# A change to a kernel

A Trainium2 kernel in Tile. Each change is traced through the code before it is run; then its result is given, and at the end why.

## The inputs

From the reference program:

~~~python
D_MODEL = 1024
BATCH = 1
SEQ = 256
DEPTH = 2
D_MIX = D_MODEL
RET_HEADS = 4
RET_HEAD_DIM = 128
RET_WIDTH = RET_HEADS * RET_HEAD_DIM
RET_CHUNK = 128
GDN_HEADS = 4
GDN_HEAD_DIM = 128
GDN_WIDTH = GDN_HEADS * GDN_HEAD_DIM
GDN_CHUNK = 64
CONV_K = 5
D_FF = 2816
MEM_LEN = 256
XATTN_HEADS = 4
XATTN_HEAD_DIM = D_MODEL // XATTN_HEADS
ROPE_BASE = 10000.0
NORM_EPS = 1e-6
N_SUBLAYERS = 4
IN_COLS = 4 * RET_WIDTH + 4 * GDN_WIDTH + 4 * GDN_HEADS
IN_SPLITS = (RET_WIDTH, 2 * RET_WIDTH, 3 * RET_WIDTH, 4 * RET_WIDTH,
             4 * RET_WIDTH + 3 * GDN_WIDTH, 4 * RET_WIDTH + 4 * GDN_WIDTH,
             4 * RET_WIDTH + 4 * GDN_WIDTH + 2 * GDN_HEADS)
DEPTH_2 = 1
CHUNK = 64
D_MIX_2 = D_MODEL
N_GROUPS = 4
GW = D_MIX_2 // N_GROUPS
HEAD_DIM = 64
N_HEADS_GROUP = GW // HEAD_DIM
ATTN_LEFT_CHUNKS = 8
N_BAND = ATTN_LEFT_CHUNKS + 1
REL_CLIP = 256
ATTN_SCALE = HEAD_DIM ** -0.5
NEG_INF = -1e30
RWKV_W_RANK = 32
RWKV_A_RANK = 32
RWKV_G_RANK = 64
LRU_CONV = 4
def setup_inputs(seed=0):
    out = dict(first_inputs(seed))
    for name, value in second_inputs(seed + 1).items():
        if name != "x":
            out[name + "_2"] = value
    return out
def setup_inputs(seed=0):
    import zlib
    import numpy as np
    out = dict(_drawn_inputs(seed))
    spreads = {}
    factors = {'gdn_norm': 3.545,
     'norm_mix_post_2': 2.952,
     'norm_mlp_pre_2': 2.791,
     'norm_mlp_post_2': 3.252,
     'attn_rel_bias_2': 5.705,
     'hgrn_norm_2': 5.191,
     'rwkv_w2_2': 4.658,
     'rwkv_a0_2': 5.795,
     'rwkv_ln_w_2': 5.56,
     'rwkv_ln_b_2': 25.096,
     'lru_conv_b_2': 28.24,
     'lru_wa_2': 139.944,
     'lru_ba_2': 200.0,
     'lru_bx_2': 200.0,
     'lru_wx_2': 34.208,
     'lru_lambda_2': 25.224,
     'lru_conv_w_2': 8.0}
    for name, (base, spread) in spreads.items():
        noise = np.random.default_rng([zlib.crc32(name.encode()), seed]).standard_normal(out[name].shape)
        drawn = base * np.exp(spread * noise) if base else spread * noise
        out[name] = __import__('jax').numpy.asarray(drawn.astype(out[name].dtype))
    for name, factor in factors.items():
        out[name] = (out[name] * factor).astype(out[name].dtype)
    return out
~~~

## The kernel

This version passes the check below. Parts that the changes do not touch are left out, as marked.

~~~python
import math
from contextlib import ExitStack
import numpy as np
import concourse.bass as bass
import concourse.tile as tile
from concourse import mybir
F32 = mybir.dt.float32
F32R = mybir.dt.float32r
U32 = mybir.dt.uint32
I32 = mybir.dt.int32
AF = mybir.ActivationFunctionType
ALU = mybir.AluOpType
AX = mybir.AxisListType
PSUM = bass.MemoryType.PSUM
EPS = 1e-6
DM = 1024
# ... lines 17 to 33 left out
GGRAM = 2.4
GTOK = 2.4
GDEC = 1.0
GAB = 1.0
GMAT = 1.2
# ... lines 39 to 44 stand in the diff
POOLN = 2
FB = ((0, 3), (1, 0), (1, 3))
W2COLS = [2048, 2176, 1792, 1920, 2304, 2432, 2560, 1024, 1152, 768, 896, 0, 128, 256, 384, 2688, 2816, 2944, 3072, 512, 640]
W2OUT = [0, 1, 6, 7, 2, 3, 4, 5]
def unit_plan():
    plan = {}
    def cols(key, arr, l, n0, nw):
        nk = 1024 // nw
        for u in range(8 // nk):
            plan[key + (u,)] = (arr, l, u * nk * 128, nk, n0, nw)
    def rows(key, arr, l, k0, n):
        for u in range(n):
            plan[key + (u,)] = (arr, l, k0 + u * 128, 1, 0, 1024)
    for l in range(2):
        for s in (1, 2):
            for j, (f0, fw) in enumerate(FBLK):
                cols((f"ffn{s}_gate", l, j), f"ffn{s}_gate", l, f0, fw)
                cols((f"ffn{s}_up", l, j), f"ffn{s}_up", l, f0, fw)
                rows((f"ffn{s}_down", l, j), f"ffn{s}_down", l, f0, fw // 128)
        for j in range(8):
            cols(("w_in", l, j), "w_in", l, j * 512, 512)
# ... lines 66 to 70 left out
    for j in range(5):
        for u in range(4):
            plan["mix2", j, u] = ("w_in_2", 0, u * 256, 2, W2COLS[j * 4:j * 4 + 4], 512)
    plan["mix2v", 0] = ("w_in_2", 0, 0, 8, W2COLS[20:21], 128)
    cols(("mix2t",), "w_in_2", 0, 1280, 512)
    for i, k in enumerate(W2OUT):
        plan["w_out2", i] = ("w_out_2", 0, k * 128, 1, 0, 1024)
# ... lines 78 to 80 left out
    return plan
# ... lines 82 to 88 left out
def pack(inputs):
    g = {k: np.asarray(v) for k, v in inputs.items()}
    a = {k: g[k] for k in ("norm_pre", "norm_post", "mem_norm", "gdn_norm")}
    a["x"], a["mem"] = g["x"][0], g["mem"][0]
    wst = np.empty((len(PLAN), 128, 1024), np.float32)
    for i, (nm, l, k0, nk, n0, nw) in enumerate(PLAN.values()):
        w = g[nm][l, k0:k0 + nk * 128]
# ... lines 96 to 98 left out
    a["wab"] = np.ascontiguousarray(g["w_in"][:, :, 4096:].reshape(2, 8, 128, 16).transpose(0, 2, 1, 3)).reshape(2, 128, 128)
# ... lines 100 to 108 left out
def pack2(g, a):
    n = lambda k: g[k + "_2"][0]
    cols = []
    def add(name, v, w=1):
        PV[name] = (sum(c.shape[1] for c in cols), w)
        v = v.reshape(-1, 128, w).transpose(1, 0, 2)
        cols.append(v.reshape(128, -1))
# ... lines 116 to 127 left out
    a["lora"] = z2[:, :768].copy()
# ... lines 129 to 145 left out
def constants():
# ... lines 147 to 155 left out
    for d in range(2):
        for b in LEVELS:
# ... lines 158 to 160 left out
            lv.append(((i[:, None] // (2 * b) == cm[None] // (2 * b)) & (rowhalf[:, None] == 1 - d)).astype(f))
    c["lvl"] = np.concatenate(lv, 1)
    p = []
    for d in range(2):
        r, cc = (m, t) if d == 0 else (t, m)
        p.append(((t // 2 == m // 2) & (cc < r)).astype(f) - np.eye(128, dtype=f))
# ... lines 167 to 178 left out
    for b in HLEV:
        hm.append((t // (2 * b) == m // (2 * b)) & ((t // b) % 2 == 0) & ((m // b) % 2 == 1))
# ... lines 181 to 184 left out
def interleave(k, main, fill, gain=1.0, gated=False):
    main = k.stream(main, "m")
    credit = 0.0
    for slack in main:
        if gated:
            k.after_main = k.last
        credit += slack * gain
        while credit > 0:
            c = next(fill, None)
            if c is None:
                credit = 0.0
                break
            credit -= c
    k.after_main = None
def rep(t, n):
    return t.rearrange("p (o c) -> p o c", o=1).to_broadcast([128, n, t.shape[1]])
def drain(gen):
    for _ in gen:
        pass
# ... lines 204 to 212 left out
def mixed(main, side, rate):
    t = 0.0
    for c in main:
        yield c
        t += c
        if t > rate:
            t = 0.0
            yield 0.5 * (next(side, None) or 0.0)
def chain(*gens):
    for g in gens:
        yield from g
class K:
    marks = None
    def __init__(self, ctx, tc, A, out):
        self.tc, self.nc, self.A, self.out = tc, tc.nc, A, out
        p = lambda n, b, **k: ctx.enter_context(tc.tile_pool(name=n, bufs=b, **k))
        self.cst = p("cst", 1)
# ... lines 230 to 233 left out
        self.hp = p("hp", HP)
        self.cp = p("cp", CP)
        self.sm = p("sm", 12)
        self.accp = p("acc", 4, space=PSUM)
# ... lines 238 to 249 stand in the diff
        nc.vector.memset(self.one, 1.0)
        self.lnsc = self.tab(1)
        nc.vector.memset(self.lnsc, math.log(128 ** -0.5))
# ... lines 253 to 258 stand in the diff
            if st == "m" and HIGH:
                with self.tc.high_priority(offset=HIGH):
                    c = next(gen, None)
            else:
                c = next(gen, None)
            self.st = old
# ... lines 265 to 270 left out
    def gate(self, ins):
        if self.anchor is not None:
            self.order_after(ins, self.anchor)
    def mark(self, label):
        if self.marks is not None:
            self.marks.append((int(self.nc.get_next_instruction_name()[2:]), label))
    def tab(self, w):
        self.used += w
        assert self.used <= self.tables.shape[1]
        return self.tables[:, self.used - w:self.used]
    def const(self, name, w):
        t = self.tab(w)
        self.gate(self.nc.sync.dma_start(t, self.A[name]))
        return t
# ... lines 285 to 290 stand in the diff
        return self.wp.tile([128, 512], dt, name=name, tag="w")
    def c(self, name, dt=F32):
        return self.cp.tile([128, 512], dt, name=name, tag="c")
# ... lines 294 to 299 stand in the diff
            return self.mbank()
        return self.accp.tile([128, 512], F32, name=name, tag="acc")
    def tbank(self):
        if self.st == "m":
            return self.bank()
        return self.trp.tile([128, 512], F32, name="tr", tag="tr")
    def mbank(self):
        return self.mmp.tile([128, 512], F32, name="mm", tag="mm")
    def bc(self, ap, w):
        return ap.rearrange("(o n) -> o n", o=1).to_broadcast([128, w])
    def bcast(self, ap, name):
        t = self.q(name)
        self.gate(self.nc.sync.dma_start(t, self.bc(ap, DM)))
        return t
    def split(self, raw, h, l, eng=None, scale=None):
        if scale is None:
            a = self.nc.scalar.copy(h, raw)
# ... lines 317 to 322 left out
    def plan(self, key, n):
        self.order += [key + (u,) for u in range(n)]
    def fetch(self):
        key = self.order.pop(0)
        raw = self.raw.tile([128, 1024], F32, name="raw")
        self.nc.sync.dma_start(raw, self.A["wst"][UIDX[key]])
# ... lines 329 to 332 left out
        for i, after in zip(self.split(raw, h, l, self.nc.gpsimd if pooled else None), self.behind or ()):
            if not pooled:
                self.order_after(i, after)
        self.queue.append((key, h, l))
    def units(self, key, n, u0=0):
        r = []
        while len(self.queue) < n + 4 and self.order:
            self.fetch()
        for u in range(n):
            k, h, l = self.queue.pop(0)
            assert k == key + (u0 + u,), (k, key)
            r.append((h, l))
        return r
# ... lines 346 to 353 left out
    def place(self, ins):
        if self.st == "m":
# ... lines 356 to 367 left out
    def newT(self, n=2):
        f = lambda nm: [self.q(nm, F32R).rearrange("p (a b) -> p a b", a=4) for _ in range(n)]
        return f("xh"), f("xl")
    def put(self, ps, T, c0, n, t, scale=None):
# ... lines 372 to 377 left out
    def toT(self, src, T, c0, n, t, scale=None):
        ps = self.tbank()
# ... lines 380 to 384 left out
    def normT(self, src, wb, T, t):
        nc = self.nc
        ss = self.small(2, "ss")
        for g in range(2):
            nc.scalar.activation(self.junk, src[:, g * 512:g * 512 + 512], AF.Square, accum_out=ss[:, g:g + 1])
        s1 = self.small(1, "s1")
        nc.gpsimd.tensor_tensor(out=s1, in0=ss[:, 0:1], in1=ss[:, 1:2], op=ALU.add)
        rs = self.rsqrt(s1, 1.0 / DM, EPS)
        for g in range(2):
            sl = slice(g * 512, g * 512 + 512)
            u = self.w("u")
            nc.vector.scalar_tensor_tensor(out=u, in0=src[:, sl], scalar=rs, in1=wb[:, sl], op0=ALU.mult, op1=ALU.mult)
            self.toT(u, T, g * 4, 4, t)
    def post(self, t, banks, wb, half):
        nc = self.nc
        ss = self.small(2, "ss2")
        for g in range(2):
            nc.scalar.activation(self.junk, banks[g], AF.Square, accum_out=ss[:, g:g + 1])
# ... lines 403 to 405 left out
        rs = self.rsqrt(s1, f / DM, f * EPS)
        for g in range(2):
            d = self.w("pd")
            sl = slice(g * 512, g * 512 + 512)
# ... lines 410 to 418 stand in the diff
            self.mm3(ps[:, :fw], *self.lhs(T, k, t), H[:, sl], L[:, sl], k == 0, k == 7)
            if k % 2 == 1 and k < 7:
                yield 1.3 * fw / 512
            if k == 3 and mid:
                mid()
        use(ps)
        yield 1.3 * fw / 512
    def proj(self, t, T, units, fw=512):
        r = []
        drain(self.proj_g(t, T, units, r.append, fw))
        return r[0]
    def projT_g(self, T, units, c, use, bank=None):
        ps = (bank or self.mbank)()
        for k in range(8):
            H, L = units[k // 2]
            sl = slice((k % 2) * 512 + c * 128, (k % 2) * 512 + (c + 1) * 128)
            self.mm3(ps[:, :256], H[:, sl], L[:, sl], T[0][k // 4][:, k % 4], T[1][k // 4][:, k % 4], k == 0, k == 7)
            if k == 3:
                yield 1.3
        use(ps[:, :256])
        yield 1.3
    def down_g(self, banks, t, T, units, k0, nk, first, last, gouter=False):
        def one(f, g):
            H, L = units[f]
# ... lines 443 to 455 left out
    def out_early(self, key, n, T, wpost, order=range(8)):
        wpost()
        self.obanks = [[self.tbank(), self.tbank()], [self.mbank(), self.mbank()]]
        us = self.units(key, n)
        for f in range(n):
            for t in range(2):
                for g in range(2):
                    H, L = us[f]
# ... lines 464 to 466 left out
    def out_late(self, key, n, T, wpost, after, order=range(8)):
        us = self.units(key, 8 - n, n)
        for t in range(2):
            drain(self.down_g(self.obanks[t], t, T, us, order[n:], 8 - n, False, True, True))
            self.post(t, self.obanks[t], wpost(), False)
            after(t)
    def linear_out_g(self, t, us, T, wpost, after, order=range(8)):
        wpost()
        banks = [self.bank(), self.bank()]
        yield from self.down_g(banks, t, T, us, order, 8, True, True, True)
        self.post(t, banks, wpost(), False)
        after(t)
    def ffn_plan(self, l, s):
        nm = f"ffn{s}"
        for j, (f0, fw) in enumerate(FBLK):
# ... lines 482 to 488 stand in the diff
        accs = [[self.bank() for g in range(2)] for t in range(2)]
        hp = [None]
        def act(t, pg, pu, fw):
            if t == 0:
                hp[0] = self.newT(1)
            s_ = self.w("sg")
            nc.scalar.activation(s_[:, :fw], pg[:, :fw], AF.Silu)
            h = self.w("hf")
            nc.vector.tensor_tensor(out=h[:, :fw], in0=pu[:, :fw], in1=s_[:, :fw], op=ALU.mult)
            self.toT(h, hp[0], 0, fw // 128, t)
            return hp[0]
        for j, (f0, fw) in enumerate(FBLK):
            n = fw // 128
            first, last = j == 0, j == len(FBLK) - 1
# ... lines 503 to 508 stand in the diff
            if first or last:
                g0 = self.proj(0, T, gu, fw)
                uu = self.units((nm + "_up", l, j), n)
                u0 = self.proj(0, T, uu, fw)
                hT = act(0, g0, u0, fw)
                g1 = self.proj(1, T, gu, fw)
                du = self.units((nm + "_down", l, j), n)
                if last:
                    dn(0, hT)
                u1 = self.proj(1, T, uu, fw)
                act(1, g1, u1, fw)
                if last:
                    self.post(0, accs[0], wpost(), True)
                    after(0)
# ... lines 523 to 525 left out
                if last:
                    self.post(1, accs[1], wpost(), True)
                    after(1)
            else:
                g0 = self.proj(0, T, gu, fw)
                g1 = self.proj(1, T, gu, fw)
                uu = self.units((nm + "_up", l, j), n)
                u0 = self.proj(0, T, uu, fw)
                hT = act(0, g0, u0, fw)
                u1 = self.proj(1, T, uu, fw)
                act(1, g1, u1, fw)
                du = self.units((nm + "_down", l, j), n)
                dn(0, hT)
                dn(1, hT)
    def rotary_tables(self):
        nc, A = self.nc, self.A
        pi = self.tab(2).bitcast(I32)
        nc.sync.dma_start(pi, A["positions"])
# ... lines 544 to 550 left out
        for t in range(2):
# ... lines 552 to 559 left out
            sn = self.tab(64)
            nc.scalar.activation(sn, ang, AF.Sin)
            cs = self.tab(64)
# ... lines 563 to 565 left out
            self.sin.append(sn)
            self.cos.append(cs)
    def flip(self, src, name):
        dst = self.q(name, F32R)
        for t in range(2):
            ps = self.bank("tp")
            self.transposes(ps, src[:, t * 512:t * 512 + 512].bitcast(F32), 4)
            self.nc.scalar.copy(dst[:, t * 512:t * 512 + 512], ps)
        return dst
    def tri_inverse(self, Mr, d, out):
        nc = self.nc
        v8 = lambda t: t.rearrange("p (h c) -> p h c", h=8)
        Y = self.q("Y", F32R)
# ... lines 579 to 581 left out
        for li, b in enumerate(LEVELS):
# ... lines 583 to 594 left out
            Y = self.flip(X, "Y")
# ... lines 596 to 602 left out
        P1s = self.cp.tile([128, 1024], F32R, name="P1s", tag="p1s", bufs=2)[:, :576]
        nc.scalar.copy(P1s[b, 64:], P1[b])
        if d:
            nc.scalar.copy(P1s[b, :64], P1[b, :64])
# ... lines 607 to 614 left out
        out.append(Y)
    def solve(self, Yv, Mv, op, R, Rr, w, n):
        nc = self.nc
        S = [slice(h * n, h * n + n) for h in range(4)]
        ps = self.bank("W")
        for h in range(4):
            self.mm(ps[:, S[h]], Yv(h), Rr[:, S[h]])
        nc.scalar.copy(w, ps[:, :4 * n])
        yield 1.2
        for it in range(REFINE):
# ... lines 625 to 628 left out
            nc.vector.tensor_tensor(out=r_, in0=R, in1=ps[:, :4 * n], op=op)
            yield 2.0
            ps = self.bank("dW")
            for h in range(4):
                self.mm(ps[:, S[h]], Yv(h), r_[:, S[h]])
# ... lines 634 to 644 stand in the diff
        tri = self.tri
# ... lines 646 to 653 stand in the diff
        nc.sync.dma_start(par[:, 8:16], self.bc(A["alog"][l], 8))
        nc.sync.dma_start(par[:, 16:24], self.bc(A["lgam"][l], 8))
        nw = self.small(1, "gdnw")
        nc.sync.dma_start(nw, A["gdn_norm"][l].rearrange("(p o) -> p o", o=1))
        nc.vector.tensor_scalar(out=nw, in0=nw, scalar1=0.5, scalar2=None, op0=ALU.mult)
        cw = self.small(60, "cw")
        nc.sync.dma_start(cw, A["conv"][l])
        nega = self.small(8, "nega")
        self.st = "m"
        zz = self.q("zz")
        self.st = "f"
        gs, betas, ngc, egcs, egts, negs = {}, {}, {}, {}, {}, {}
        E = [None, None]
        def z_use(t):
            return lambda ps: self.silu2(zz[:, t * 512:t * 512 + 512], ps)
        def ab():
            v2 = lambda x: x.rearrange("p (t c) -> p t c", t=2)
            pb = lambda x: x.rearrange("p (o c) -> p o c", o=1).to_broadcast([128, 2, 8])
            ps = self.bank("ab")
            for t in range(2):
                for k in range(8):
                    sl = slice(k * 16, k * 16 + 16)
                    self.mm3(ps[:, t * 16:t * 16 + 16], *self.lhs(T, k, t), wabh[:, sl], wabl[:, sl], k == 0, k == 7)
            yield 1.0
            z = self.small(32, "z16")
            p2 = v2(ps[:, :32])
            nc.vector.tensor_tensor(out=v2(z)[:, :, :8], in0=p2[:, :, :8], in1=pb(par[:, :8]), op=ALU.add)
            nc.vector.tensor_scalar(out=v2(z)[:, :, 8:], in0=p2[:, :, 8:], scalar1=-1.0, scalar2=None, op0=ALU.mult)
            e = self.small(32, "e16")
            nc.scalar.activation(e, z, AF.Abs)
            nc.scalar.activation(e, e, AF.Exp, scale=-1.0)
            e = self.log1p_small(e, 32)
            sp = self.small(32, "sp16")
            nc.vector.scalar_tensor_tensor(out=sp, in0=z, scalar=0.0, in1=e, op0=ALU.max, op1=ALU.add)
            g = self.small(16, "g8")
            nc.vector.tensor_tensor(out=v2(g), in0=v2(sp)[:, :, :8], in1=pb(nega), op=ALU.mult)
            b = self.small(16, "beta")
            nc.scalar.activation(v2(b), v2(sp)[:, :, 8:], AF.Exp, scale=-1.0)
            yield 4.0
            ps = self.bank("cum")
            for t in range(2):
                gs[t], betas[t] = g[:, t * 8:t * 8 + 8], b[:, t * 8:t * 8 + 8]
                for d in range(2):
                    c, o = gs[t][:, d * 4:d * 4 + 4], t * 16 + d * 4
                    self.mm(ps[:, o:o + 4], tri[:, d * 128:d * 128 + 128], c)
                    self.mm(ps[:, o + 8:o + 12], tri[:, 256 + d * 128:384 + d * 128], c)
            gc, ng = self.small(16, "ngc"), self.small(16, "negegc")
            nc.vector.tensor_scalar(out=v2(gc), in0=v2(ps[:, :32])[:, :, :8], scalar1=-1.0, scalar2=None, op0=ALU.mult)
            ee = self.small(32, "ee")
            nc.scalar.activation(ee, ps[:, :32], AF.Exp)
            nc.vector.tensor_scalar(out=v2(ng), in0=v2(ee)[:, :, :8], scalar1=-1.0, scalar2=None, op0=ALU.mult)
            for t in range(2):
                ngc[t], negs[t] = gc[:, t * 8:t * 8 + 8], ng[:, t * 8:t * 8 + 8]
                egcs[t], egts[t] = ee[:, t * 16:t * 16 + 8], ee[:, t * 16 + 8:t * 16 + 16]
            yield 1.0
        def decay():
            for d in range(2):
                E[d] = self.q("E")
                for t in range(2):
                    R = self.bank("R")
                    o = E[d][:, t * 512:t * 512 + 512]
                    self.mm(v4(R), self.identr, rep(self.madd[:, d * 128:d * 128 + 128], 4), True, False)
                    for h in H4:
                        c = d * 4 + h
                        self.mm(R[:, S4[h]], gs[t][:, c:c + 1].to_broadcast([128, 128]), tri[:, d * 128:d * 128 + 128], False, h == 3)
                    for h in H4:
                        c = d * 4 + h
                        nc.scalar.activation(o[:, S4[h]], R[:, S4[h]], AF.Exp, bias=ngc[t][:, c:c + 1])
# ... lines 722 to 732 stand in the diff
        def qkv(kinds):
            for kind, blk in kinds:
                us = self.units(("w_in", l, blk), 4)
                tl = self.q("conv")
# ... lines 737 to 739 left out
                for h in H4:
                    def use(ps, h=h):
                        c0 = ((blk - 4) * 4 + h) * 5
                        o = tl[:, h * 256:h * 256 + 256]
                        st = self.h("st")
                        nc.scalar.copy(st, ps)
                        nc.scalar.activation(o, st, AF.Copy, scale=cw[:, c0 + 2:c0 + 3])
                        for i in (0, 1, 3, 4):
# ... lines 748 to 750 left out
                            eng.scalar_tensor_tensor(out=o[:, lo:hi], in0=st[:, lo + d:hi + d], scalar=cw[:, c0 + i:c0 + i + 1],
                                                     in1=o[:, lo:hi], op0=ALU.mult, op1=ALU.add)
                    yield from self.projT_g(T, us, h, use)
# ... lines 754 to 764 left out
                                    self.mm(ssp[kind][:, c:c + 1], sq[:, hh * 256 + t * 128:hh * 256 + t * 128 + 128], self.one)
        nrm = {}
        def norms(kind):
            ssb = self.small(8, "ssb")
# ... lines 769 to 775 stand in the diff
        def ret_vg():
            us = self.units(("w_in", l, 3), 4)
            rg.append(self.q("rg"))
            for t in range(2):
                yield from self.proj_g(t, T, us, lambda ps: self.silu2(rg[0][:, t * 512:t * 512 + 512], ps))
            us = self.units(("w_in", l, 2), 4)
            rv.append(self.q("rv"))
            for t in range(2):
                yield from self.proj_g(t, T, us, lambda ps: nc.scalar.copy(rv[0][:, t * 512:t * 512 + 512], ps))
        def ret_proj():
# ... lines 786 to 789 left out
            def mid():
                while late:
                    late.pop(0)()
            for kind, blk in (("q", 0), ("k", 1)):
                us = self.units(("w_in", l, blk), 4)
                RT[kind] = self.q("rT")
                for t in range(2):
                    def use(ps):
# ... lines 798 to 802 left out
                        def fin(r_=r_, dst=v4(RT[kind])[:, :, t * 128:t * 128 + 128]):
                            tp = self.tbank()
                            self.transposes(tp, r_, 4)
                            nc.scalar.copy(dst, v4(tp))
                        late.append(fin)
                    yield from self.proj_g(t, T, us, use, mid=mid)
            mid()
        mT = []
        def retention():
            self.mark("ret2")
            rel = self.q("rel")
            self.gate(nc.sync.dma_start(rel, A["rel"]))
            PT = []
            for h in H4:
# ... lines 817 to 819 left out
                nc.scalar.activation(d_, rel[:, :512], AF.Copy, scale=par[:, 16 + h:17 + h])
                nc.vector.scalar_tensor_tensor(out=d_, in0=rel[:, 512:], scalar=par[:, 20 + h:21 + h], in1=d_, op0=ALU.mult, op1=ALU.add)
                nc.scalar.activation(d_, d_, AF.Exp, bias=self.lnsc)
                ps = self.mbank()
# ... lines 824 to 827 left out
                PT.append(p_)
                yield 0.9
            mT.append(self.newT())
            for t in range(2):
                ps = self.mbank()
                st = self.small(24, "bst")
                mv = self.small(8, "mv")
                for h in H4:
                    for j in range(2):
                        self.mm(ps[:, S4[h]], PT[h][:, j * 256 + t * 128:j * 256 + t * 128 + 128], rv[0][:, j * 512 + h * 128:j * 512 + h * 128 + 128], j == 0, j == 1)
                    nc.vector.bn_stats(st[:, h * 6:h * 6 + 6], ps[:, S4[h]])
                    nc.vector.bn_aggr(mv[:, h * 2:h * 2 + 2], st[:, h * 6:h * 6 + 6])
                yield 1.7
                mv2 = mv.rearrange("p (h two) -> p h two", two=2)
                rs = self.rsqrt(mv2[:, :, 1], 4.0, 4 * EPS, 4)
                y = self.w("ry")
                for h in H4:
                    nc.vector.tensor_scalar(out=y[:, S4[h]], in0=ps[:, S4[h]], scalar1=mv[:, h * 2:h * 2 + 1], scalar2=rs[:, h:h + 1], op0=ALU.subtract, op1=ALU.mult)
# ... lines 846 to 860 stand in the diff
        Mn, Mr, At, Y, cc = {}, {}, {}, ([], []), []
        kt, vn = [None], [None]
        rnk = self.small(8, "rnk")
        def gram():
# ... lines 865 to 868 left out
            for t in range(2):
                nk = n_[:, t * 4:t * 4 + 4]
                nc.vector.reciprocal(rnk[:, t * 4:t * 4 + 4], nk)
                nc.vector.tensor_scalar(out=rnk[:, t * 4:t * 4 + 4], in0=rnk[:, t * 4:t * 4 + 4], scalar1=0.5, scalar2=None, op0=ALU.mult)
                n2 = self.small(4, "nk2")
                nc.vector.tensor_tensor(out=n2, in0=nk, in1=nk, op=ALU.mult)
                c = self.small(8, "cc")
                for d in range(2):
                    nc.vector.tensor_tensor(out=c[:, d * 4:d * 4 + 4], in0=betas[t][:, d * 4:d * 4 + 4], in1=n2, op=ALU.mult)
                cc.append(c)
            for t in range(2):
# ... lines 880 to 885 left out
                for d in range(2):
                    M = Mn[d][:, ts_]
                    for h in H4:
                        nc.vector.scalar_tensor_tensor(out=M[:, S4[h]], in0=G[:, S4[h]], scalar=cc[t][:, d * 4 + h:d * 4 + h + 1],
# ... lines 890 to 893 left out
        def qk():
            for t in range(2):
# ... lines 896 to 900 left out
                for d in range(2):
                    At[d] = E[d]
                    a_ = e_ = E[d][:, t * 512:t * 512 + 512]
                    for h in H4:
                        nc.vector.scalar_tensor_tensor(out=a_[:, S4[h]], in0=Q[:, S4[h]], scalar=cc[t][:, d * 4 + h:d * 4 + h + 1],
                                                       in1=e_[:, S4[h]], op0=ALU.mult, op1=ALU.mult)
                yield 1.0
        def tok():
            kt[0], vn[0] = self.q("kt"), self.q("vn")
            for t in range(2):
                kp = self.bank("kp")
                sc = self.small(4, "ksc")
                nc.vector.tensor_tensor(out=sc, in0=egts[t][:, t * 4:t * 4 + 4], in1=cc[t][:, t * 4:t * 4 + 4], op=ALU.mult)
# ... lines 914 to 919 left out
                for h in H4:
                    sl = slice(h * 256 + t * 128, h * 256 + t * 128 + 128)
                    self.tr(vp[:, S4[h]], F["v"][:, sl])
                    nc.scalar.activation(vn[0][:, S4[t * 4 + h]], vp[:, S4[h]], AF.Copy, scale=rnk[:, t * 4 + h:t * 4 + h + 1])
# ... lines 924 to 926 left out
        def apply(d, t, R, Rr):
# ... lines 928 to 930 left out
            yield from self.solve(lambda h: Y[d][0][:, sl(h)], lambda h: Mn[d][:, sl(h)], ALU.subtract, R, Rr, W[d][:, t * 512:t * 512 + 512], 128)
        def chunks(d):
# ... lines 933 to 935 left out
            nc.scalar.copy(vr, va)
            yield from apply(d, ta, va, vr)
# ... lines 938 to 941 left out
            nc.scalar.copy(S, ps)
# ... lines 943 to 950 left out
            nc.scalar.copy(rr_, rhs)
# ... lines 952 to 958 left out
            yield from apply(d, tb, rhs, rr_)
        def gdn_out(t):
# ... lines 961 to 969 left out
            for h in H4:
                nc.scalar.activation(self.junk[:, S4[h]], o[:, S4[h]], AF.Square, accum_out=ms[:, h:h + 1])
# ... lines 972 to 981 left out
            self.toT(y, mT[0], 4, 4, t, nw)
            yield 0.5
        interleave(self, gram(), fill, GGRAM)
        self.mark("levels")
        interleave(self, rr(self.tri_inverse(Mr[0], 0, Y[0]), self.tri_inverse(Mr[1], 1, Y[1])), fill, GAIN)
        while not late_ok:
            next(fill)
        self.mark("qk")
        interleave(self, chain(tok(), qk()), fill, GTOK)
        self.mark("chunks")
        interleave(self, rr(chunks(0), chunks(1)), fill, CGAIN, True)
        while not mT:
            next(fill)
        self.mark("gdn out")
        interleave(self, rr(gdn_out(0), gdn_out(1)), fill, CGAIN, True)
        self.mark("rest")
# ... lines 998 to 1035 stand in the diff
            for c in range(4):
                yield from self.projT_g(T, us, c, lambda ps: nc.scalar.activation(QT[j][:, c * 256:c * 256 + 256], ps, AF.Copy, scale=1.0 / 16))
            qdone.add(j)
        def att(t, j):
            while j not in qdone:
                yield 0.7
            sc = self.bank("sc")
            for hh in range(2):
                for c in range(2):
                    self.mm(sc[:, hh * 256:hh * 256 + 256], QT[j][:, (hh * 2 + c) * 256 + t * 128:(hh * 2 + c) * 256 + t * 128 + 128],
                            KT[j][:, (hh * 2 + c) * 256:(hh * 2 + c) * 256 + 256], c == 0, c == 1)
# ... lines 1047 to 1050 left out
            sm = self.small(2, "psum")
            for hh in range(2):
                sl = slice(hh * 256, hh * 256 + 256)
                nc.scalar.activation(p_[:, sl], sc[:, sl], AF.Exp, bias=mx[:, hh:hh + 1], accum_out=sm[:, hh:hh + 1])
            rc = self.small(2, "rc")
            nc.vector.reciprocal(rc, sm)
# ... lines 1057 to 1063 left out
            nc.scalar.copy(pt, tp)
# ... lines 1065 to 1068 left out
            for hh in range(2):
                for dc in range(2):
                    c = hh * 2 + dc
                    for m in range(2):
                        self.mm(op[:, c * 128:c * 128 + 128], V[m][:, j * 512 + c * 128:j * 512 + c * 128 + 128],
# ... lines 1074 to 1080 stand in the diff
        ou = self.units(("xattn_o", l), 8)
        for t in range(2):
            drain(self.linear_out_g(t, ou, oT, wpost, after))
    def mix2_plan(self):
        self.plan(("mix2t",), 4)
        for j in range(5):
            self.plan(("mix2", j), 4)
        self.plan(("mix2v",), 1)
        self.plan(("w_out2",), 8)
# ... lines 1090 to 1107 left out
    def mix2_consts(self):
        nc, A = self.nc, self.A
        self.pv = self.tab(A["pv"].shape[1])
        nc.sync.dma_start(self.pv, A["pv"])
        k = self.k2 = {}
        new = lambda name, w: k.setdefault(name, self.tab(w))
# ... lines 1114 to 1152 left out
    def mix2_tables(self):
# ... lines 1154 to 1159 left out
        nc.sync.dma_start(self.rst, self.A["rst"])
        nc.sync.dma_start(self.lrubd, self.A["lrubd"])
    def mix2(self, T, wpost, after):
        nc, A, k2 = self.nc, self.A, self.k2
# ... lines 1164 to 1168 left out
        V = nc.vector.tensor_tensor
# ... lines 1170 to 1173 left out
        mT = []
        self.st = "m"
# ... lines 1176 to 1185 left out
        self.st = "f"
        IG = self.q("IG")
        def ig_use(t):
            def f(ps):
                nc.scalar.copy(IG[:, t * 256:t * 256 + 256], ps[:, :256])
                self.silu2(IG[:, 512 + t * 256:768 + t * 256], ps[:, 256:512])
            return f
        us = self.units(("mix2t",), 4)
        for t in range(2):
            drain(self.proj_g(t, T, us, ig_use(t)))
# ... lines 1196 to 1198 left out
        def shift(dst, mi):
            def use(ps):
                st = self.h("st")
# ... lines 1202 to 1212 left out
        def block(j):
            if j < 5:
                us = self.units(("mix2", j), 4)
# ... lines 1216 to 1218 left out
            else:
                us = self.units(("mix2v",), 1)
# ... lines 1221 to 1230 left out
        drain(block(0))
# ... lines 1232 to 1408 left out
        def head_stats(src, eps, centred):
            if centred:
                st, mv = self.small(24, "bst"), self.small(8, "mv")
# ... lines 1412 to 1450 left out
        def attention():
# ... lines 1452 to 1457 left out
            for t, hs in ((0, (0, 2, 1, 3)), (1, (0, 2)), (1, (1, 3))):
# ... lines 1459 to 1473 left out
                sm = self.small(4, "asm")
# ... lines 1475 to 1498 left out
        def conv_use(f):
            def use(ps):
                st = self.h("st")
# ... lines 1502 to 1509 left out
        def gelu2(out):
            def use(ps):
# ... lines 1512 to 1553 left out
        def hgrn():
# ... lines 1555 to 1594 left out
            for lv, b in enumerate(HLEV):
# ... lines 1596 to 1600 left out
                if b == 64:
# ... lines 1602 to 1614 left out
                    for o in range(2):
# ... lines 1616 to 1619 left out
                        nc.scalar.copy(A8[:, o * 256:o * 256 + 256], ps[:, :256])
                else:
                    V(out=bl(x_)[:, :, 1], in0=bl(c_)[:, :, 1], in1=ref, op=ALU.subtract)
                ACT(x_, x_, AF.Exp)
                V(out=bl(x_)[:, :, 0], in0=bl(x_)[:, :, 0], in1=bl(k_)[:, :, 0], op=ALU.mult)
# ... lines 1625 to 1629 left out
            for t in range(2):
# ... lines 1631 to 1637 left out
                nc.scalar.copy(o[:, :256], ps[:, :256])
                _, rs = head_stats(o, 16 * EPS, False)
# ... lines 1640 to 1646 left out
                self.putc(ps, mT, 2, 2, t)
                yield 1.0
        def fill_all():
            yield from b1
            yield from block(2)
            hg = self.stream(hgrn(), "h")
            yield from mixed(chain(block(3), block(4), block(5)), hg, HRATE)
            self.mark("m2 side")
            mT.extend(self.newT())
            self.side = True
            yield from rr(self.stream(rr(attention(), lru()), SIDE), hg)
            yield from self.out_early(("w_out2",), 6, mT, wpost, W2OUT)
        fill = fill_all()
        interleave(self, rw_prep(), fill, GAIN2)
        self.mark("m2 mats")
        interleave(self, rw_mats(), fill, GMAT)
        self.mark("m2 levels")
        interleave(self, self.tri_inverse(P["Mr"], 0, YY), fill, GLEV2)
        self.mark("m2 chunks")
        interleave(self, rw_chunks(), fill, G2C, G2G)
        self.mark("m2 out")
        while not mT:
            next(fill)
        interleave(self, rr(rw_out(0), rw_out(1)), fill, G2C, G2G)
        self.mark("m2 rest")
        drain(fill)
        self.mark("w_out2")
        self.out_late(("w_out2",), 6, mT, wpost, after, W2OUT)
# ... lines 1675 to 1678 left out
    def mlp_plan(self):
        for j in range(8):
            self.plan(("mlp1", j), 4)
            self.plan(("mlp2", j), 4)
    def mlp(self, T, wpost, after):
# ... lines 1684 to 1686 left out
        for j in range(8):
            last = j == 7
            if last:
                wpost()
            us = self.units(("mlp1", j), 4)
            hT = self.newT(1)
# ... lines 1693 to 1698 left out
            for t in range(2):
                act(t, self.proj(t, T, us))
            us = self.units(("mlp2", j), 4)
            for t in range(2):
                drain(self.down_g(accs[t], t, hT, us, 0, 4, j == 0, last, last))
                if last:
                    self.post(t, accs[t], wpost(), False)
                    after(t)
    def mixer_tables(self):
        nc = self.nc
# ... lines 1709 to 1715 stand in the diff
        self.lvl = self.const("lvl", 640)
        self.pair = self.const("pair", 256)
        self.rotary_tables()
    def run(self, nsub=10):
        A, nc = self.A, self.nc
# ... lines 1721 to 1734 left out
        norm = lambda l, s, w: self.bcast(A[two[s, w]] if l == 2 else A["norm_" + w][l, s], "w" + w)
        for g in range(2):
            nc.sync.dma_start(self.x[0][:, g * 512:g * 512 + 512], A["x"][:128, g * 512:g * 512 + 512])
        self.anchor = None
        self.ident = self.const("ident", 128)
        wp = norm(*subs[0], "pre")
        self.fetch()
        nc.sync.dma_start(self.x[1], A["x"][128:])
        T = self.newT()
# ... lines 1744 to 1750 stand in the diff
            if (l, s) == (2, 0):
                self.mix2_tables()
            nT = []
            bw = {}
            def po(l=l, s=s, i=i, bw=bw):
# ... lines 1756 to 1760 left out
            if i + 1 < len(subs):
                def after(t, bw=bw, nT=nT, nl=subs[i + 1]):
                    if t == 0:
                        nT.extend(self.newT())
                    self.normT(self.x[t], bw["pre"], nT, t)
                    if t == (nl in FB):
                        self.behind = self.put_
            else:
                def after(t):
                    for g in range(2):
                        nc.sync.dma_start(self.out[t * 128:(t + 1) * 128, g * 512:g * 512 + 512], self.x[t][:, g * 512:g * 512 + 512])
# ... lines 1772 to 1780 stand in the diff
def kernel(**inputs):
    from concourse import bacc
    from concourse.bass_utils import run_bass_kernel_spmd
    arrays = {"in_" + k: np.ascontiguousarray(v) for k, v in pack(inputs).items()}
    nc = bacc.Bacc("TRN2", target_bir_lowering=False, num_devices=1)
    A = {k[3:]: nc.dram_tensor(k, v.shape, mybir.dt.from_np(v.dtype), kind="ExternalInput").ap() for k, v in arrays.items()}
    out = nc.dram_tensor("out", (256, DM), F32, kind="ExternalOutput").ap()
    with tile.TileContext(nc, auto_bufs=True, schedule_with_timeline_sim=True) as tc, ExitStack() as ctx:
        K(ctx, tc, A, out).run()
    r = run_bass_kernel_spmd(nc, [arrays], core_ids=[0])
    return np.asarray(r.results[0]["out"]).reshape(1, 256, DM)
~~~

## The check

Each version is built for the chip and then run in the instruction-level simulator with its race detector on. The run must end, and the outputs must be finite and agree with the reference within bounds. A version can fail by a data race, a semaphore race, a deadlock, NaN or inf, wrong values, a read of memory that it has not written, or a refusal by the build. The simulator fills memory that was never written with NaN and refuses most reads of bytes that still belong to an earlier tile. Tile gives a tile its slot at its first write; tiles of one tag take their slots in the order in which the code first writes them, while other ready work may be reordered; a deadlock over slots is found when the kernel is built. The race detector takes semaphore waits and drains, with what follows from them, as order. Queue order serves between TensorE's matmuls and transposes, except in the row-tile case below; on another engine it does not order a compute instruction's write after an earlier compute instruction's read, whatever the distance. It also counts as data races, when nothing orders them, two engines on one PSUM bank and 32-partition quadrant, reads included; two matmuls from different row tiles of one tiling mode into one bank and quadrant; and two Pool instructions in which different Q7 cores both read or both write the same 16 partitions, the cores being counted from each operand's start partition. A wait on an engine's compute instruction covers its earlier compute instructions. Most reads of SBUF or PSUM bytes last written under another tensor's name are refused, padding included.

## Change 1, to the kernel above

~~~diff
--- before.py
+++ after.py
@@ -39,6 +39,7 @@
 GLEV2 = 1.5
 HP = 2
 WP = 3
+LASTING = ('par', 'gdnw', 'cw', 'nega', 'g8', 'beta', 'ngc', 'negegc', 'ee', 'cc', 'rnk', 'nk2')
 CP = 6
 CPOOL = ""
 POOLED = ("w_in",)
@@ -238,12 +239,13 @@
         self.mmp = p("mmp", 2, space=PSUM)
         self.trp = p("trp", 2, space=PSUM)
         nc = self.nc
-        self.tables, self.used = self.cst.tile([128, 2200], F32, name="tables"), 0
+        self.tables, self.used = self.cst.tile([128, 7700], F32, name="tables"), 0
         self.x = []
         for t in range(2):
-            xt = self.cst.tile([128, DM], F32, name=f"x{t}")
-            self.x.append(xt)
-        self.junk = self.cst.tile([128, 512], mybir.dt.bfloat16, name="junk")
+            self.x.append(self.tab(DM))
+        self.junk = self.tab(256).bitcast(mybir.dt.bfloat16)
+        self.rtile = self.cst.tile([128, 1032], F32R, name="rtile")
+        self.keys = self.tab(2048)
         self.mhalf = self.tab(1)
         nc.vector.memset(self.mhalf, -0.5)
         self.one = self.tab(1)
@@ -253,6 +255,7 @@
         self.order, self.queue, self.nfetch, self.anchor, self.st = [], [], 0, None, "f"
         self.last = self.after_main = self.behind = None
         self.side = False
+        self.lasting = {}
     def stream(self, gen, st):
         while True:
             old, self.st = self.st, st
@@ -285,6 +288,19 @@
     def q(self, name, dt=F32):
         st = "m" if self.st == "m" else "f"
         return self.qp[st].tile([128, 1024], dt, name=name, tag="q" + st)
+    def own(self, name, dt, tag, bufs):
+        return self.cst.tile([128, 1024], dt, name=name, tag=tag, bufs=bufs)
+    def early_mem(self, l):
+        f = lambda nm: [self.own(nm, F32R, "memT", 4).rearrange("p (a b) -> p a b", a=4) for _ in range(2)]
+        mT = f("xh"), f("xl")
+        self.st = "m"
+        wb = self.bcast(self.A["mem_norm"][l], "wmem")
+        srcs = [self.q("mem") for _ in range(2)]
+        self.st = "f"
+        for t in range(2):
+            self.gate(self.nc.sync.dma_start(srcs[t], self.A["mem"][t * 128:(t + 1) * 128]))
+            self.normT(srcs[t], wb, mT, t)
+        return mT
     def w(self, name, dt=F32):
         if self.st in "sh":
             return self.wp.tile([128, 512], dt, name=name, tag="ws", bufs=WS)
@@ -294,6 +310,12 @@
     def h(self, name):
         return self.hp.tile([128, 256], F32, name=name, tag="h")
     def small(self, w, name="small"):
+        if name in LASTING:
+            if name not in self.lasting:
+                self.lasting[name] = [self.tab(2 * w), 0]
+            s = self.lasting[name]
+            s[1] ^= 1
+            return s[0][:, s[1] * w:s[1] * w + w]
         return self.sm.tile([128, w], F32, name=name, tag=f"s{w}{self.st}", bufs=8 if w <= 32 else 2)
     def bank(self, name="bank"):
         if self.st == "s":
@@ -410,9 +432,9 @@
             nc.vector.scalar_tensor_tensor(out=d, in0=banks[g], scalar=rs, in1=wb[:, sl], op0=ALU.mult, op1=ALU.mult)
             xg = self.x[t][:, sl]
             nc.vector.tensor_tensor(out=xg, in0=xg, in1=d, op=ALU.add)
-    def proj_g(self, t, T, units, use, fw=512, mid=None):
+    def proj_g(self, t, T, units, use, fw=512, mid=None, bank=None):
         nk = 1024 // fw
-        ps = self.mbank()
+        ps = (bank or self.mbank)()
         for k in range(8):
             H, L = units[k // nk]
             sl = slice((k % nk) * fw, (k % nk + 1) * fw)
@@ -482,7 +504,7 @@
             self.plan((nm + "_gate", l, j), fw // 128)
             self.plan((nm + "_up", l, j), fw // 128)
             self.plan((nm + "_down", l, j), fw // 128)
-    def ffn(self, l, s, T, wpost, after):
+    def ffn(self, l, s, T, wpost, after, side=None):
         nc = self.nc
         nm = f"ffn{s}"
         self.mark("ffn")
@@ -503,6 +525,8 @@
             gu = self.units((nm + "_gate", l, j), n)
             if j == TBJ and self.tri is None:
                 self.mixer_tables()
+            if j == 4 and side:
+                side()
             dn = lambda t, hT: drain(self.down_g(accs[t], t, hT, du, 0, n, first, last, last))
             if last:
                 wpost()
@@ -634,11 +658,14 @@
             nc.vector.tensor_tensor(out=w, in0=ps[:, :4 * n], in1=w, op=ALU.add)
             yield 1.2
     def mixer_plan(self, l):
-        for b in (7, 5, 3, 2, 4, 6, 0, 1):
+        for j in range(2):
+            self.plan(("xattn_k", l, j), 4)
+        for b in (5, 3, 2, 4, 6, 7, 0, 1):
             self.plan(("w_in", l, b), 4)
         self.plan(("w_out", l), 8)
-    def mixer(self, l, T, wpost, after):
+    def mixer(self, l, T, memT, wpost, after):
         nc, A = self.nc, self.A
+        KT = []
         H4 = range(4)
         S4 = [slice(h * 128, h * 128 + 128) for h in range(8)]
         v4 = lambda t, n=4: t.rearrange("p (h c) -> p h c", h=n)
@@ -646,8 +673,7 @@
         self.mark("ab")
         wab = self.small(128, "wab")
         nc.sync.dma_start(wab, A["wab"][l])
-        wabh = self.sm.tile([128, 128], F32R, name="wabh", bufs=1)
-        wabl = self.sm.tile([128, 128], F32R, name="wabl", bufs=1)
+        wabh, wabl = self.rtile[:, :128], self.rtile[:, 128:256]
         self.split(wab, wabh, wabl)
         par = self.small(24, "par")
         nc.sync.dma_start(par[:, 0:8], self.bc(A["dtb"][l], 8))
@@ -722,11 +748,8 @@
                     yield 2.0
         nc.scalar.activation(nega, par[:, 8:16], AF.Exp)
         nc.vector.tensor_scalar(out=nega, in0=nega, scalar1=-1.0, scalar2=None, op0=ALU.mult)
-        us = self.units(("w_in", l, 7), 4)
-        drain(self.proj_g(0, T, us, z_use(0)))
-        zg = self.proj_g(1, T, us, z_use(1))
-        interleave(self, ab(), zg, GAB)
-        drain(zg)
+        keys = self.mem_keys(l, *memT, KT)
+        interleave(self, ab(), keys, GAB)
         self.mark("qkv")
         F = {}
         ssp = {}
@@ -769,7 +792,8 @@
             nc.vector.tensor_copy(ssb, ssp[kind][:, :8])
             nrm[kind] = self.rsqrt(ssb, 1.0, 4 * EPS, 8)
         qg = qkv((("k", 5),))
-        interleave(self, decay(), qg, GDEC)
+        interleave(self, decay(), chain(keys, qg), GDEC)
+        drain(keys)
         drain(qg)
         norms("k")
         RT, rv, rg = {}, [], []
@@ -846,15 +870,18 @@
                 nc.gpsimd.tensor_tensor(out=y, in0=y, in1=rg[0][:, t * 512:t * 512 + 512], op=ALU.mult)
                 self.toT(y, mT[0], 0, 4, t)
                 yield 0.3
-        late_ok, memT = [], []
+        late_ok, again = [], []
         def fill_all():
             yield from ret_vg()
             yield from qkv((("q", 4), ("v", 6)))
             norms("q")
             late_ok.append(1)
+            us = self.units(("w_in", l, 7), 4)
+            for t in range(2):
+                yield from self.proj_g(t, T, us, z_use(t))
             yield from ret_proj()
             yield from retention()
-            memT.extend(self.mem_norm(l))
+            again.extend(self.mem_norm(l))
             yield from self.out_early(("w_out", l), 4, mT[0], wpost)
         self.mark("gram")
         fill = fill_all()
@@ -998,38 +1025,40 @@
         drain(fill)
         self.mark("w_out")
         self.out_late(("w_out", l), 4, mT[0], wpost, after)
-        return memT
-    def mem_norm(self, l):
+        return again, KT
+    def mem_norm(self, l, mT=None):
         nc, A = self.nc, self.A
         wb = self.bcast(A["mem_norm"][l], "wmem")
-        mT = self.newT()
+        mT = mT or self.newT()
         for t in range(2):
             src = self.q("mem")
             self.gate(nc.sync.dma_start(src, A["mem"][t * 128:(t + 1) * 128]))
             self.normT(src, wb, mT, t)
         return mT
     def xattn_plan(self, l):
-        for n in ("k", 0), ("k", 1), ("v", 0), ("q", 0), ("q", 1), ("v", 1):
+        for n in ("v", 0), ("q", 0), ("q", 1), ("v", 1):
             self.plan((f"xattn_{n[0]}", l, n[1]), 4)
         self.plan(("xattn_o", l), 8)
-    def xattn(self, l, T, mT, wpost, after):
+    def mem_keys(self, l, xh, xl, KT):
+        for j in range(2):
+            KT.append(self.keys[:, j * 1024:(j + 1) * 1024])
+            us = self.units(("xattn_k", l, j), 4)
+            for c in range(4):
+                yield from self.projT_g((xh, xl), us, c, lambda ps: self.nc.scalar.copy(KT[j][:, c * 256:c * 256 + 256], ps))
+    def xattn(self, l, T, mem, wpost, after):
         nc = self.nc
         self.mark("xattn")
+        mT, KT = mem
         self.st = "m"
-        KT = [self.q("KT") for _ in range(2)]
         V = [self.q("V") for _ in range(2)]
         QT = [self.q("QT") for _ in range(2)]
         self.st = "f"
         oT = self.newT()
         done, qdone = set(), set()
-        def kproj(j):
-            us = self.units(("xattn_k", l, j), 4)
-            for c in range(4):
-                yield from self.projT_g(mT, us, c, lambda ps: nc.scalar.copy(KT[j][:, c * 256:c * 256 + 256], ps), self.bank if j == 0 else None)
         def vproj(j):
             us = self.units(("xattn_v", l, j), 4)
             for t in range(2):
-                yield from self.proj_g(t, mT, us, lambda ps: nc.scalar.copy(V[t][:, j * 512:j * 512 + 512], ps))
+                yield from self.proj_g(t, mT, us, lambda ps: nc.scalar.copy(V[t][:, j * 512:j * 512 + 512], ps), bank=self.bank if j == 0 else None)
             done.add(j)
         def qproj(j):
             us = self.units(("xattn_q", l, j), 4)
@@ -1074,7 +1103,7 @@
                                 pt[:, (hh * 2 + m) * 128:(hh * 2 + m) * 128 + 128], m == 0, m == 1)
             self.put(op, oT, j * 4, 4, t)
             yield 0.5
-        fill = chain(kproj(0), kproj(1), vproj(0), qproj(0), qproj(1), vproj(1))
+        fill = chain(vproj(0), qproj(0), qproj(1), vproj(1))
         interleave(self, rr(*(att(t, j) for j in range(2) for t in range(2))), fill, XGAIN)
         drain(fill)
         self.mark("wo")
@@ -1709,7 +1738,7 @@
         self.tri = self.const("tri", 512)
         madd = self.w("madd0")
         nc.sync.dma_start(madd[:, :256], self.A["madd"])
-        rtab = self.cst.tile([128, 384], F32R, name="rtab")
+        rtab = self.rtile[:, 256:640]
         self.identr, self.madd = rtab[:, :128], rtab[:, 128:]
         nc.vector.tensor_copy(self.identr, self.ident)
         nc.vector.tensor_copy(self.madd, madd[:, :256])
@@ -1744,7 +1773,7 @@
         for t in range(2):
             self.normT(self.x[t], wp, T, t)
         self.tri = None
-        kv = None
+        kv, mem = None, []
         for i, (l, s) in enumerate(subs):
             if self.tri is None and s != 3 and (s or l == 2):
                 self.mixer_tables()
@@ -1772,9 +1801,9 @@
             if l == 2:
                 (self.mix2 if s == 0 else self.mlp)(T, po, after)
             elif s == 0 or s == 3:
-                self.ffn(l, 1 if s == 0 else 2, T, po, after)
+                self.ffn(l, 1 if s == 0 else 2, T, po, after, (lambda: mem.append(self.early_mem(l))) if s == 0 else None)
             elif s == 1:
-                kv = self.mixer(l, T, po, after)
+                kv = self.mixer(l, T, mem.pop(), po, after)
             else:
                 self.xattn(l, T, kv, po, after)
             T = nT
~~~

### Trace

1. The hunks, in order:
   - `LASTING` lists twelve `small` names.
   - `tables` grows from 2200 to 7700 columns. `x`, `junk` (bitcast to bf16) and `keys` (2048) become slices of it, and `rtile` [128,1032] F32R is new.
   - `self.lasting` is new, as are `own` and `early_mem`: tag `memT`, 4 buffers of 4096 B, plus three `qm` tiles.
   - `small` takes LASTING names from two alternating table slices.
   - `proj_g` gets `bank`, and `ffn` gets `side` at `j == 4`.
   - `mixer_plan` puts `xattn_k` first and moves block 7 after 6.
   - `wabh`/`wabl` become `rtile` columns 0–255.
   - Z projection leaves the head of the mixer for `fill_all`, and `mem_keys` takes its place.
   - `xattn` loses `kproj` and the two `KT` tiles, and `vproj(0)` uses `self.bank`.
   - `rtab` becomes `rtile[:, 256:640]`, and `run` passes `mem`.

2. Do the table columns suffice for `assert self.used <= self.tables.shape[1]`? New fixed use is 2048 + 256 + 2048 = 4352. The LASTING pairs take par 48, gdnw 2, cw 120, nega 16, g8 32, beta 32, ngc 32, negegc 32, ee 64, cc 16, rnk 16 and nk2 8, which is 418. The old use passed its assertion at 2200 or less. The sum is at most 6970 of 7700, provided left-out lines use none of these names at another width.

3. SBUF space. Tables add 22000 B, old `x` and `junk` give back 9216, `rtile` less `rtab` and the two wab tiles adds 1568, and `memT` adds 16384. Growth is about 30 KB per partition, less the vanished `s60f` tag (8 × 240 B). The buffer counts of `qp`, `raw` and the weight pools are left out, so the total cannot be formed. This stays an open risk, not a finding.

4. Do two alternating slices hold everything alive? `cc` is called for t=0 and t=1. The flip gives slice 1, then slice 0, and both are live until `qk` and `tok`, in different columns. `nk2` is read straight after its write. The others are called once per layer, so layer 0 uses slice 1 and layer 1 uses slice 0. All three thirds of `par` are written by DMA before reads; `nega` is written by the Exp before `ab` reads it. No LASTING value is overwritten while needed in the printed lines.

5. `junk` is 256 fp32 columns seen as 512 bf16. `self.junk[:, S4[h]]` ends at 512, so it is in bounds. It is only a destination of Square. The bytes start on a 4-byte boundary, and keep the tensor name `tables`.

6. `rtile`: `split` writes 0:256 before `ab` reads `wabh[:, sl]`, with k=7 ending at 128. `identr` and `madd` sit at 256:640, written by the two `tensor_copy`. The ranges are disjoint, and each read column has a writer. In layer 1 the split rewrites columns that layer 0's `ab` read; this is write-after-read on one tile, which the dependency tracking orders by a wait.

7. `early_mem` runs inside `ffn` while `accs` holds four `acc` banks. Does it need a fifth? `self.st = "f"` is restored before the loop, so `toT` calls `tbank()` and gets `trp`, not `acc`. The three `qm` tiles (`wmem`, `mem`, `mem`) come when no mixer or xattn tile is live; the passing xattn held six `qm` tiles at once (KT, V, QT), so three fit. The four `memT` tiles fit four slots. Layer 1's four first writes wait only for layer 0's `mem_keys` reads, which are earlier in the code. Does `j == 4` occur? 2816 columns in blocks of at most 512 need at least six, so index 4 is reached and `mem.pop()` finds an entry.

8. Weight queue order against `assert k == key + (u0 + u,)`. The plan is k0, k1, 5, 3, 2, 4, 6, 7, 0, 1, w_out. Consumption:
   - `keys` takes k0 and k1; `chain(keys, qg)` starts block 5 only when `keys` is exhausted.
   - `drain(keys)` then `drain(qg)` completes whatever remains. Advancing `keys` outside its suspended chain is legal.
   - `fill_all` takes 3, 2, then 4, 6, then 7, then 0, 1.
   - `xattn` takes v0, q0, q1, v1, o, equal to its plan.

   Every key matches.

9. Is `zz` complete before it is read? Its name is passed only to `z_use` in print; the reader is presumably in the left-out part of `gdn_out`. Both `proj_g` runs finish before `ret_proj`, which precedes `retention`, where `mT.append` happens. `while not mT: next(fill)` stands before `gdn_out` is interleaved, so the writes precede in code and Tile makes the wait.

10. Does the late first write of `zz` deadlock `qm`? Earlier, `zz` occupied a slot from the head of the mixer through the main stream. Now it occupies one from a later point, so the number of live `qm` tiles at any code position in the mixer is no larger. Main tiles written after `zz` in code may wait for it. The `zz` write depends on fill projections, earlier weights and, when gated, earlier main instructions. All of these edges point backwards in code, so no cycle forms.

11. `mem_keys` values: `*memT` unpacks to the lists `xh`, `xl`, and `projT_g` reads `T[0][k // 4][:, k % 4]`. For k=0 that is tile 0 part 0, for k=5 tile 1 part 1, for k=7 tile 1 part 3. The copy goes to columns c·256 of `KT[j]`, with c=3 ending at 1024; `use` is called within its own trip, so `j` and `c` are current. `att` reads (hh·2+c)·256, the same layout. Both slices are filled before `drain(keys)` returns. Layer 1 rewrites them after layer 0's `att` reads.

12. PSUM: `mem_keys` takes `mm` banks while `ab` and `decay`, in stream "m", take `acc`. `vproj(0)` takes one `acc` bank at a time in 512 columns, exactly 2 KiB, released after its copy; `kproj(0)` used the same tag before. Accumulation starts at k=0 in its own bank, so no second group shares a zero region; the Trainium skill's PSUM page says that a first matmul clears the bits of the whole bank on the 32-partition quadrants that it writes.

13. Weighing: no printed line leaves bytes unwritten, mismatches units or closes a wait cycle. The riskiest new access is the read of `keys` in `att`, closed by `drain(keys)` and the code-order dependency. The remaining doubt is SBUF space, a build refusal that the printed lines cannot settle. A pass is the forecast.

Verdict before the run: it passes the check (chance of passing: 72 in 100).

### Result

The version read memory that it had not written, or went out of bounds.

~~~text
RuntimeError: Attempt to read data for sbuf tensor tables_91 (id: 6) accessed memory that's uninitialized
~~~

## Trying a fix

The message reports a read of unwritten bytes in `tables_91`, which now contains `keys`. `interleave(self, decay(), chain(keys, qg), GDEC)` holds the only reference to that chain. When the call returns, Python closes the chain and, through `yield from`, the suspended `keys`. `drain(keys)` then finds nothing.

`keys` needs 16 steps of 1.3. `ab` yields 1, 4, 1 and buys 1+3+1; `decay` yields 2.0 four times and buys 2+2+1+2. That makes 12 steps: block 0 whole, block 1 for c=0 and 1. Both units were fetched, so no assertion fires. Table columns 3840 to 4351 stay unwritten, and `att(t, 1)` reads them at `hh=1`. Steps 8 and 11 trusted the drain.

The chain must outlive the call: name it and drain it. The other printed fills are named already.

~~~diff
--- before.py
+++ after.py
@@ -793,7 +793,7 @@
             nrm[kind] = self.rsqrt(ssb, 1.0, 4 * EPS, 8)
         qg = qkv((("k", 5),))
-        interleave(self, decay(), chain(keys, qg), GDEC)
-        drain(keys)
-        drain(qg)
+        kq = chain(keys, qg)
+        interleave(self, decay(), kq, GDEC)
+        drain(kq)
         norms("k")
         RT, rv, rg = {}, [], []
~~~

The name `kq` keeps the chain alive, so its drain runs the last four steps of `keys` and then all of `qg`. Both halves of `keys` are written before `att` reads them, and the weight order stays k0, k1, 5. No SBUF tile or table column is added; in each mixer call four more projection steps and two copies are emitted. The build got past space and slots before. What remains is a fault later in the run, such as a race or wrong values, that the early stop hid. Chance of passing: 88 in 100.

The patched version passed the check.

The run confirms that the chain, kept by name and drained, lets every key column be written; the patched version was not run on a chip. It cures the fault, adds no order and gives up nothing of the change. The step count of 12 likely holds, but it assumes that the left-out lines of `stream` pass each yield on unchanged. "Both units were fetched" is inexact: `self.plan(("xattn_k", l, j), 4)` gives each block four units.

## Why change 1 failed

The rule is Python's: a suspended generator that loses its last reference is closed, and `yield from` passes the close on to the inner generator, even one that still has a name. The kernel before the change handed `zg` and `qg` themselves to `interleave` and kept their names, so neither was closed. A chip would be harmed: part of the key projections is absent from the program, so attention would use stale bytes (not run).

The trace in hindsight. Step 8 went wrong: "`drain(keys)` then `drain(qg)` completes whatever remains. Advancing `keys` outside its suspended chain is legal." It assumed that the chain stays suspended. Asking who still refers to the chain once `interleave` returns would have exposed the fault before the run.

Step 11 repeated the assumption in "Both slices are filled before `drain(keys)` returns", and step 13 named the very read that fails, `keys` in `att`, then closed it with the same drain. Its "no printed line leaves bytes unwritten" was therefore false as well: the call that drops the chain is printed. Tile's code-order dependencies cannot help where the writing instructions were never emitted.

Step 3 miscounts the vanished `s60f` tag as 8 × 240 B. `bufs=8 if w <= 32 else 2` gives 2 × 240 B; this does not affect the result. The sums in step 2 (418 and 6970) hold.

To carry over. When a change wraps a generator in another that delegates to it by `yield from`, as `chain` does, and later drains the inner one by name, check that something still holds the wrapper: dropping it closes the inner generator in which it is suspended, and that generator's remaining instructions are never emitted.
